# Where the vector engine takes the fourth modulation vector, relative to the paired-head attention of the first block

A Trainium2 kernel in raw Bass, reviewed for correctness before it was run.

## The reference

~~~python
import jax, jax.numpy as jnp
from jax import lax
import numpy as np
import math
D_MODEL = 2048
BATCH = 1
SEQ = 256
DEPTH = 2
CHUNK = 64
QBLOCK = 128
N_A_LAYERS = DEPTH // 2
N_B_LAYERS = DEPTH - N_A_LAYERS
EXPAND = 2
W_A = EXPAND * D_MODEL
POOL_WINDOWS = (2, 4, 8, 16)
N_POOL_GROUPS = len(POOL_WINDOWS)
G_A = W_A // N_POOL_GROUPS
N_HEADS = 16
QK_NOPE = 128
QK_ROPE = 64
QK_HEAD = QK_NOPE + QK_ROPE
V_HEAD = 128
KV_LORA = 512
Q_LORA = 512
W_B = N_HEADS * V_HEAD
ROPE_THETA = 10000.0
EPS = 1e-6
def rmsnorm(x, g):
    x32 = x.astype(jnp.float32)
    r = x32 * lax.rsqrt(jnp.mean(x32 * x32, axis=-1, keepdims=True) + EPS)
    return (r * g.astype(jnp.float32)).astype(x.dtype)
def rope_tables(positions):
    inv = ROPE_THETA ** (-jnp.arange(0, QK_ROPE, 2, dtype=jnp.float32) / QK_ROPE)
    ang = positions.astype(jnp.float32)[..., None] * inv
    return jnp.cos(ang), jnp.sin(ang)
def apply_rope(t, cos, sin):
    c = cos[:, :, None, :].astype(t.dtype)
    s = sin[:, :, None, :].astype(t.dtype)
    t1, t2 = t[..., : QK_ROPE // 2], t[..., QK_ROPE // 2:]
    return jnp.concatenate([t1 * c - t2 * s, t2 * c + t1 * s], axis=-1)
def qk_norm_rope(t, g, cos, sin):
    t = rmsnorm(t, g)
    return jnp.concatenate([t[..., :QK_NOPE], apply_rope(t[..., QK_NOPE:], cos, sin)], axis=-1)
def causal_mean_pool(u, w):
    B, S, C = u.shape
    u32 = u.astype(jnp.float32)
    c0 = jnp.concatenate([jnp.zeros((B, 1, C), jnp.float32), jnp.cumsum(u32, axis=1)], axis=1)
    padded = jnp.pad(c0, ((0, 0), (w - 1, 0), (0, 0)))
    window_sum = c0[:, 1:] - padded[:, :S]
    count = jnp.minimum(jnp.arange(1, S + 1, dtype=jnp.float32), float(w))
    return (window_sum / count[None, :, None]).astype(u.dtype)
def pool_mixer_layer(x, norm_g, w_in, w_group, scale, w_out):
    B, S, _ = x.shape
    h = rmsnorm(x, norm_g)
    proj = h @ w_in
    u, gate = proj[..., :W_A], proj[..., W_A:]
    u = u.reshape(B, S, N_POOL_GROUPS, G_A)
    pooled = jnp.stack(
        [causal_mean_pool(u[:, :, gi], w) - u[:, :, gi] for gi, w in enumerate(POOL_WINDOWS)],
        axis=2)
    y = jnp.einsum('bsgc,gcd->bsgd', pooled, w_group).reshape(B, S, W_A) * scale
    y = y * jax.nn.silu(gate)
    return x + y @ w_out
def shared_kv(x, kv_norm_g, kv_w_a, kv_latent_g, kv_w_b, k_norm_g, cos, sin):
    B, S, _ = x.shape
    h = rmsnorm(x, kv_norm_g)
    ckv = h @ kv_w_a
    c, k_rope = ckv[..., :KV_LORA], ckv[..., KV_LORA:]
    c = rmsnorm(c, kv_latent_g)
    kv = (c @ kv_w_b).reshape(B, S, N_HEADS, QK_NOPE + V_HEAD)
    k_nope, v = kv[..., :QK_NOPE], kv[..., QK_NOPE:]
    k_rope = jnp.broadcast_to(k_rope[:, :, None, :], (B, S, N_HEADS, QK_ROPE))
    k = qk_norm_rope(jnp.concatenate([k_nope, k_rope], axis=-1), k_norm_g, cos, sin)
    return k, v
def chunk_causal_attention(q, k, v):
    S = q.shape[1]
    scale = QK_HEAD ** -0.5
    outs = []
    for i in range(S // QBLOCK):
        q0, k_end = i * QBLOCK, (i + 1) * QBLOCK
        s = jnp.einsum('bqhd,bkhd->bhqk', q[:, q0:k_end], k[:, :k_end],
                       preferred_element_type=jnp.float32) * scale
        q_chunk = (q0 + jnp.arange(QBLOCK)) // CHUNK
        k_chunk = jnp.arange(k_end) // CHUNK
        mask = k_chunk[None, :] <= q_chunk[:, None]
        s = jnp.where(mask[None, None], s, -1e30)
        p = jax.nn.softmax(s, axis=-1).astype(v.dtype)
        outs.append(jnp.einsum('bhqk,bkhd->bqhd', p, v[:, :k_end]))
    return jnp.concatenate(outs, axis=1)
def mla_layer(x, k, v, norm_g, w_in, q_latent_g, w_q_b, q_norm_g, w_out, cos, sin):
    B, S, _ = x.shape
    h = rmsnorm(x, norm_g)
    proj = h @ w_in
    q_lat, gate = proj[..., :Q_LORA], proj[..., Q_LORA:]
    q = (rmsnorm(q_lat, q_latent_g) @ w_q_b).reshape(B, S, N_HEADS, QK_HEAD)
    q = qk_norm_rope(q, q_norm_g, cos, sin)
    o = chunk_causal_attention(q, k, v).reshape(B, S, W_B)
    return x + (o * jax.nn.silu(gate)) @ w_out
def first_inputs(seed: int = 0) -> dict:
    key = jax.random.key(seed)
    ks = jax.random.split(key, 24)
    f32 = jnp.float32
    def w(k, shape, fan_in):
        return jax.random.normal(k, shape, f32) * (fan_in ** -0.5)
    def gain(k, shape):
        return 1.0 + 0.02 * jax.random.normal(k, shape, f32)
    x = jax.random.normal(ks[0], (BATCH, SEQ, D_MODEL), f32)
    offsets = jax.random.randint(ks[1], (BATCH,), 0, 64, dtype=jnp.int32) * CHUNK
    positions = (offsets[:, None] + jnp.arange(SEQ, dtype=jnp.int32)[None, :]).astype(jnp.int32)
    return {
        "x": x,
        "positions": positions,
        "a_norm_g": gain(ks[2], (N_A_LAYERS, D_MODEL)),
        "a_w_in": w(ks[3], (N_A_LAYERS, D_MODEL, 2 * W_A), D_MODEL),
        "a_w_group": w(ks[4], (N_A_LAYERS, N_POOL_GROUPS, G_A, G_A), G_A),
        "a_scale": gain(ks[5], (N_A_LAYERS, W_A)),
        "a_w_out": w(ks[6], (N_A_LAYERS, W_A, D_MODEL), W_A),
        "kv_norm_g": gain(ks[7], (D_MODEL,)),
        "kv_w_a": w(ks[8], (D_MODEL, KV_LORA + QK_ROPE), D_MODEL),
        "kv_latent_g": gain(ks[9], (KV_LORA,)),
        "kv_w_b": w(ks[10], (KV_LORA, N_HEADS * (QK_NOPE + V_HEAD)), KV_LORA),
        "k_norm_g": gain(ks[11], (QK_HEAD,)),
        "b_norm_g": gain(ks[12], (N_B_LAYERS, D_MODEL)),
        "b_w_in": w(ks[13], (N_B_LAYERS, D_MODEL, Q_LORA + W_B), D_MODEL),
        "b_q_latent_g": gain(ks[14], (N_B_LAYERS, Q_LORA)),
        "b_w_q_b": w(ks[15], (N_B_LAYERS, Q_LORA, N_HEADS * QK_HEAD), Q_LORA),
        "b_q_norm_g": gain(ks[16], (N_B_LAYERS, QK_HEAD)),
        "b_w_out": w(ks[17], (N_B_LAYERS, W_B, D_MODEL), W_B),
    }
def first_block(x, positions, a_norm_g, a_w_in, a_w_group, a_scale, a_w_out,
              kv_norm_g, kv_w_a, kv_latent_g, kv_w_b, k_norm_g,
              b_norm_g, b_w_in, b_q_latent_g, b_w_q_b, b_q_norm_g, b_w_out):
    cos, sin = rope_tables(positions)
    k = v = None
    for layer in range(DEPTH):
        if layer < N_A_LAYERS:
            x = pool_mixer_layer(x, a_norm_g[layer], a_w_in[layer], a_w_group[layer],
                                 a_scale[layer], a_w_out[layer])
        else:
            if layer == N_A_LAYERS:
                k, v = shared_kv(x, kv_norm_g, kv_w_a, kv_latent_g, kv_w_b, k_norm_g, cos, sin)
            j = layer - N_A_LAYERS
            x = mla_layer(x, k, v, b_norm_g[j], b_w_in[j], b_q_latent_g[j], b_w_q_b[j],
                          b_q_norm_g[j], b_w_out[j], cos, sin)
    return x
DEPTH_2 = 1
HEAD_DIM = 64
A_HEADS = 16
A_KV_HEADS = 2
WINDOW = 128
BLOCK = 128
B_HEADS = 16
KV_RANK = 256
IDX_HEADS = 16
IDX_DIM = 64
TOPK_MAX = 256
NUM_BUCKETS = 32
MAX_DISTANCE = 128
D_FF = 5632
CONV_WIDTH = 3
NEG_INF = -1e30
IDX_SCALE = IDX_DIM ** -0.5 * IDX_HEADS ** -0.5
MIX_WIDTH = (A_HEADS + B_HEADS) * HEAD_DIM
A_Q = A_HEADS * HEAD_DIM
A_KV = A_KV_HEADS * HEAD_DIM
B_Q = B_HEADS * HEAD_DIM
I_Q = IDX_HEADS * IDX_DIM
IN_WIDTH = A_Q + 2 * A_KV + B_Q + KV_RANK + I_Q + IDX_DIM + IDX_HEADS
SPLIT_POINTS = (
    A_Q,
    A_Q + A_KV,
    A_Q + 2 * A_KV,
    A_Q + 2 * A_KV + B_Q,
    A_Q + 2 * A_KV + B_Q + KV_RANK,
    A_Q + 2 * A_KV + B_Q + KV_RANK + I_Q,
    A_Q + 2 * A_KV + B_Q + KV_RANK + I_Q + IDX_DIM,
)
def rms_norm(x, g):
    xf = x.astype(jnp.float32)
    y = xf * lax.rsqrt(jnp.mean(xf * xf, axis=-1, keepdims=True) + EPS)
    return (y * g.astype(jnp.float32)).astype(x.dtype)
def rel_bucket(dist):
    n = jnp.maximum(dist, 0)
    max_exact = NUM_BUCKETS // 2
    nf = jnp.maximum(n, 1).astype(jnp.float32)
    large = max_exact + (jnp.log(nf / max_exact) / math.log(MAX_DISTANCE / max_exact)
                         * (NUM_BUCKETS - max_exact)).astype(jnp.int32)
    large = jnp.minimum(large, NUM_BUCKETS - 1)
    return jnp.where(n < max_exact, n, large)
def swa_attention(q, k, v, sinks, rel_table):
    Bsz, T, H, D = q.shape
    nblk = T // BLOCK
    G = H // A_KV_HEADS
    qb = q.reshape(Bsz, nblk, BLOCK, A_KV_HEADS, G, D)
    pad = ((0, 0), (BLOCK, 0), (0, 0), (0, 0))
    kp = jnp.pad(k, pad).reshape(Bsz, nblk + 1, BLOCK, A_KV_HEADS, D)
    vp = jnp.pad(v, pad).reshape(Bsz, nblk + 1, BLOCK, A_KV_HEADS, D)
    kb = jnp.concatenate([kp[:, :-1], kp[:, 1:]], axis=2)
    vb = jnp.concatenate([vp[:, :-1], vp[:, 1:]], axis=2)
    s = jnp.einsum('bnqkgd,bnskd->bnkgqs', qb, kb).astype(jnp.float32) * (D ** -0.5)
    i = jnp.arange(BLOCK, dtype=jnp.int32)[:, None]
    j = jnp.arange(2 * BLOCK, dtype=jnp.int32)[None, :]
    dist = i + BLOCK - j
    in_window = (dist >= 0) & (dist < WINDOW)
    key_pos = jnp.arange(nblk, dtype=jnp.int32)[:, None, None] * BLOCK - BLOCK + j[None]
    valid = in_window[None] & (key_pos >= 0)
    bias = jnp.transpose(rel_table[rel_bucket(dist)], (2, 0, 1))
    bias = bias.reshape(A_KV_HEADS, G, BLOCK, 2 * BLOCK).astype(jnp.float32)
    s = jnp.where(valid[None, :, None, None], s + bias[None, None], NEG_INF)
    sink = sinks.astype(jnp.float32).reshape(A_KV_HEADS, G)[None, None, :, :, None, None]
    m = jnp.maximum(jnp.max(s, axis=-1, keepdims=True), sink)
    e = jnp.exp(s - m)
    p = e / (jnp.sum(e, axis=-1, keepdims=True) + jnp.exp(sink - m))
    o = jnp.einsum('bnkgqs,bnskd->bnqkgd', p.astype(v.dtype), vb)
    return o.reshape(Bsz, T, H * D)
def dsa_attention(q, c_kv, w_uk, w_uv, q_idx, k_idx, w_idx, rel_table):
    Bsz, T, H, D = q.shape
    nblk = T // BLOCK
    topk = min(TOPK_MAX, T // 4)
    scale = D ** -0.5
    key_pos = jnp.arange(T, dtype=jnp.int32)
    def one_block(blk):
        start = blk * BLOCK
        qpos = start + jnp.arange(BLOCK, dtype=jnp.int32)
        qi = lax.dynamic_slice_in_dim(q_idx, start, BLOCK, axis=1)
        wi = lax.dynamic_slice_in_dim(w_idx, start, BLOCK, axis=1)
        qb = lax.dynamic_slice_in_dim(q, start, BLOCK, axis=1)
        dots = jnp.einsum('bqhd,bsd->bqhs', qi, k_idx).astype(jnp.float32)
        index_score = jnp.einsum('bqh,bqhs->bqs', wi.astype(jnp.float32),
                                 jax.nn.relu(dots)) * IDX_SCALE
        causal = key_pos[None, :] <= qpos[:, None]
        index_score = jnp.where(causal[None], index_score, NEG_INF)
        _, sel = lax.top_k(index_score, topk)
        c_sel = jax.vmap(lambda ck, ix: ck[ix])(c_kv, sel)
        q_lat = jnp.einsum('bqhd,hrd->bqhr', qb, w_uk)
        s = jnp.einsum('bqhr,bqkr->bqhk', q_lat, c_sel).astype(jnp.float32) * scale
        dist = qpos[None, :, None] - sel
        bias = jnp.moveaxis(rel_table[rel_bucket(dist)], -1, 2).astype(jnp.float32)
        s = jnp.where((dist >= 0)[:, :, None, :], s + bias, NEG_INF)
        p = jax.nn.softmax(s, axis=-1).astype(c_sel.dtype)
        o_lat = jnp.einsum('bqhk,bqkr->bqhr', p, c_sel)
        o = jnp.einsum('bqhr,hrd->bqhd', o_lat, w_uv)
        return o.reshape(Bsz, BLOCK, H * D)
    out = lax.map(one_block, jnp.arange(nblk, dtype=jnp.int32))
    return jnp.transpose(out, (1, 0, 2, 3)).reshape(Bsz, T, H * D)
def conv_ffn(h, w_up, conv_w, conv_b, w_down):
    u, g = jnp.split(h @ w_up, 2, axis=-1)
    u = lax.conv_general_dilated(
        u, conv_w[:, None, :], window_strides=(1,), padding=((CONV_WIDTH - 1, 0),),
        dimension_numbers=('NWC', 'WIO', 'NWC'), feature_group_count=D_FF) + conv_b
    return (jax.nn.silu(u) * g) @ w_down
def second_inputs(seed: int = 0) -> dict:
    key = jax.random.key(seed)
    ks = jax.random.split(key, 20)
    f32 = jnp.float32
    nrm = lambda k, shape, s: jax.random.normal(k, shape, f32) * s
    return {
        "x": nrm(ks[0], (BATCH, SEQ, D_MODEL), 1.0),
        "c": nrm(ks[1], (BATCH, D_MODEL), 1.0),
        "w_mod": nrm(ks[2], (DEPTH_2, D_MODEL, 6 * D_MODEL), D_MODEL ** -0.5),
        "b_mod": nrm(ks[3], (DEPTH_2, 6 * D_MODEL), 0.02),
        "norm_attn": 1.0 + nrm(ks[4], (DEPTH_2, D_MODEL), 0.02),
        "w_in": nrm(ks[5], (DEPTH_2, D_MODEL, IN_WIDTH), D_MODEL ** -0.5),
        "attn_sinks": nrm(ks[6], (DEPTH_2, A_HEADS), 0.5),
        "kv_norm": 1.0 + nrm(ks[7], (DEPTH_2, KV_RANK), 0.02),
        "w_uk": nrm(ks[8], (DEPTH_2, B_HEADS, KV_RANK, HEAD_DIM), KV_RANK ** -0.5),
        "w_uv": nrm(ks[9], (DEPTH_2, B_HEADS, KV_RANK, HEAD_DIM), KV_RANK ** -0.5),
        "rel_bias": nrm(ks[10], (NUM_BUCKETS, A_HEADS + B_HEADS), 0.3),
        "w_out": nrm(ks[11], (DEPTH_2, MIX_WIDTH, D_MODEL), MIX_WIDTH ** -0.5),
        "norm_ffn": 1.0 + nrm(ks[12], (DEPTH_2, D_MODEL), 0.02),
        "w_up": nrm(ks[13], (DEPTH_2, D_MODEL, 2 * D_FF), D_MODEL ** -0.5),
        "conv_w": nrm(ks[14], (DEPTH_2, CONV_WIDTH, D_FF), CONV_WIDTH ** -0.5),
        "conv_b": nrm(ks[15], (DEPTH_2, D_FF), 0.02),
        "w_down": nrm(ks[16], (DEPTH_2, D_FF, D_MODEL), D_FF ** -0.5),
        "norm_final": 1.0 + nrm(ks[17], (D_MODEL,), 0.02),
    }
def second_block(x, c, w_mod, b_mod, norm_attn, w_in, attn_sinks, kv_norm, w_uk, w_uv,
              rel_bias, w_out, norm_ffn, w_up, conv_w, conv_b, w_down, norm_final):
    Bsz, T, _ = x.shape
    rel_a = rel_bias[:, :A_HEADS]
    rel_b = rel_bias[:, A_HEADS:]
    c_act = jax.nn.silu(c)
    for l in range(DEPTH_2):
        mod = c_act @ w_mod[l] + b_mod[l]
        sh1, sc1, g1, sh2, sc2, g2 = [m[:, None, :] for m in jnp.split(mod, 6, axis=-1)]
        h = rms_norm(x, norm_attn[l]) * (1.0 + sc1) + sh1
        qa, ka, va, qb, ckv, qi, ki, wi = jnp.split(h @ w_in[l], SPLIT_POINTS, axis=-1)
        qa = qa.reshape(Bsz, T, A_HEADS, HEAD_DIM)
        ka = ka.reshape(Bsz, T, A_KV_HEADS, HEAD_DIM)
        va = va.reshape(Bsz, T, A_KV_HEADS, HEAD_DIM)
        qb = qb.reshape(Bsz, T, B_HEADS, HEAD_DIM)
        ckv = rms_norm(ckv, kv_norm[l])
        qi = qi.reshape(Bsz, T, IDX_HEADS, IDX_DIM)
        out_a = swa_attention(qa, ka, va, attn_sinks[l], rel_a)
        out_b = dsa_attention(qb, ckv, w_uk[l], w_uv[l], qi, ki, wi, rel_b)
        mix = jnp.concatenate([out_a, out_b], axis=-1) @ w_out[l]
        x = x + g1 * mix
        h = rms_norm(x, norm_ffn[l]) * (1.0 + sc2) + sh2
        x = x + g2 * conv_ffn(h, w_up[l], conv_w[l], conv_b[l], w_down[l])
    return rms_norm(x, norm_final)
def setup_inputs(seed=0):
    out = dict(first_inputs(seed))
    for name, value in second_inputs(seed + 1).items():
        if name != "x":
            out[name + "_2"] = value
    return out
def reference(
    x, positions, a_norm_g, a_w_in, a_w_group, a_scale, a_w_out, kv_norm_g, kv_w_a, kv_latent_g,
    kv_w_b, k_norm_g, b_norm_g, b_w_in, b_q_latent_g, b_w_q_b, b_q_norm_g, b_w_out, c_2,
    w_mod_2, b_mod_2, norm_attn_2, w_in_2, attn_sinks_2, kv_norm_2, w_uk_2, w_uv_2, rel_bias_2,
    w_out_2, norm_ffn_2, w_up_2, conv_w_2, conv_b_2, w_down_2, norm_final_2,
):
    x = first_block(
        x, positions, a_norm_g, a_w_in, a_w_group, a_scale, a_w_out, kv_norm_g, kv_w_a,
        kv_latent_g, kv_w_b, k_norm_g, b_norm_g, b_w_in, b_q_latent_g, b_w_q_b, b_q_norm_g,
        b_w_out,
    )
    return second_block(
        x, c_2, w_mod_2, b_mod_2, norm_attn_2, w_in_2, attn_sinks_2, kv_norm_2, w_uk_2, w_uv_2,
        rel_bias_2, w_out_2, norm_ffn_2, w_up_2, conv_w_2, conv_b_2, w_down_2, norm_final_2,
    )
_drawn_inputs = setup_inputs
def setup_inputs(seed=0):
    import zlib
    import numpy as np
    out = dict(_drawn_inputs(seed))
    spreads = {}
    factors = {'a_norm_g': 3.294,
     'a_scale': 4.562,
     'kv_norm_g': 8.0,
     'kv_latent_g': 8.0,
     'k_norm_g': 8.0,
     'b_norm_g': 8.0,
     'b_q_latent_g': 8.0,
     'b_q_norm_g': 8.0,
     'norm_attn_2': 17.196,
     'attn_sinks_2': 64.0,
     'kv_norm_2': 64.0,
     'norm_ffn_2': 33.792,
     'conv_b_2': 62.104,
     'norm_final_2': 7.812,
     'b_mod_2': 3.54,
     'rel_bias_2': 8.0}
    for name, (base, spread) in spreads.items():
        noise = np.random.default_rng([zlib.crc32(name.encode()), seed]).standard_normal(out[name].shape)
        drawn = base * np.exp(spread * noise) if base else spread * noise
        out[name] = __import__('jax').numpy.asarray(drawn.astype(out[name].dtype))
    for name, factor in factors.items():
        out[name] = (out[name] * factor).astype(out[name].dtype)
    return out
~~~

## The kernel before

This version deadlocked:

~~~text
DeadlockException: Deadlock detected!
simulate(): machine quiescent with 49 timeline(s) still parked — deadlock:
  core 0 I-16061: parked on DeviceAcquire { device: Engine { engine: PE, component: WAIT_STAGE }, role: OTHER, parts: DeviceParts { mask: 65535, mode: 0 } }
  core 0 I-16061: parked on SemWait { wait: SyncWait { sync_type: semaphore, id: 147, ant_name: Some("mod_ready"), wait_mode: sem_ge_imm, wait_value: Some(5), wait_reg: None }, receive_overhead_ns: 29 }
  core 0 I-16062: parked on DeviceAcquire { device: Engine { engine: PE, component: WAIT_STAGE }, role: OTHER, parts: DeviceParts { mask: 65535, mode: 0 } }
  core 0 I-16063: parked on DeviceAcquire { device: Engine { engine: PE, component: WAIT_STAGE }, role: OTHER, parts: DeviceParts { mask: 65535, mode: 0 } }
  core 0 I-16064: parked on DeviceAcquire { device: Engine { engine: PE, component: WAIT_STAGE }, role: OTHER, parts: DeviceParts { mask: 65535, mode: 0 } }
  core 0 I-16065: parked on DeviceAcquire { device: Engine { engine: PE, component: WAIT_STAGE }, role: OTHER, parts: DeviceParts { mask: 65535, mode: 0 } }
  core 0 I-16066: parked on DeviceAcquire { device: Engine { engine: PE, component: WAIT_STAGE }, role: OTHER, parts: DeviceParts { mask: 65535, mode: 0 } }
  core 0 I-16067: parked on DeviceAcquire { device: Engine { engine: PE, component: WAIT_STAGE }, role: OTHER, parts: DeviceParts { mask: 65535, mode: 0 } }
[cut]
~~~

Parts that the change does not touch are left out, as marked.

~~~python
from contextlib import ExitStack
import numpy as np
import concourse.bass as bass
from concourse import mybir
F32 = mybir.dt.float32
F32R = mybir.dt.float32r
I32 = mybir.dt.int32
ALU = mybir.AluOpType
ACT = mybir.ActivationFunctionType
AX = mybir.AxisListType
P = 128
TOK = 256
HALVES = TOK // P
D = 2048
KD = D // P
EPS = 1e-6
NEG = -1e30
POOL_WINDOWS = (2, 4, 8, 16)
GROUPS = len(POOL_WINDOWS)
W_A = 2 * D
G_A = W_A // GROUPS
PAD = max(POOL_WINDOWS)
HEADS = 16
NOPE, ROPE, VD, LORA = 128, 64, 128, 512
QK = NOPE + ROPE
CHUNK = 64
PAIRS = HEADS // 2
HD = 64
TILES = HEADS * HD // P
RANK = 256
TOPK = 64
WINDOW = 128
BUCKETS = 32
DFF = 5632
KF = DFF // P
FBLOCKS = DFF // 512
IDX_SCALE = HD ** -0.5 * HEADS ** -0.5
COL_QA, COL_KA, COL_VA, COL_QB, COL_C, COL_QI, COL_KW = 0, 1024, 1152, 1280, 2304, 2560, 3584
KW = HD + HEADS
T_KA, T_VA, T_QB, T_C, T_QI = COL_KA // P, COL_VA // P, COL_QB // P, COL_C // P, COL_QI // P
PROJ = COL_KW // P
N_VEC = 17
RING = 4
AHEAD = 3
SLAB_K = 2
SLAB_N = 512
SLAB = SLAB_K * SLAB_N
SC = P + TOK
V_A_NORM, V_A_SCALE, V_KV_NORM, V_KV_LAT, V_B_NORM, V_Q_LAT = 0, 16, 48, 64, 68, 84
V_NORM_ATTN, V_C, V_KV_NORM2, V_KN, V_QN, V_KR, V_QR, V_KRS, V_QRS = 88, 104, 120, 122, 123, 124, 125, 126, 127
V_BMOD, V_NORM_FFN, V_NORM_FIN, V_CONV, V_CONVB = 128, 224, 240, 256, 256 + 3 * KF
V_ROWS = V_CONVB + KF
TWO_PI_A = 6.28125
TWO_PI_B = float(np.float32(np.round((2 * np.pi - TWO_PI_A) * 2 ** 21) / 2 ** 21))
TWO_PI_C = float(2 * np.pi - TWO_PI_A - TWO_PI_B)
ROUND = 1.5 * 2 ** 23
PI_CLAMP = 3.1415925
def constants():
# ... lines 59 to 70 left out
    parts["rcount"] = np.tile(np.concatenate([1 / np.minimum(t + 1, w) for w in POOL_WINDOWS])[None], (P, 1))
    parts["rwindow"] = np.tile(np.array([1 / w for w in POOL_WINDOWS])[None], (P, 1))
    parts["inv_freq"] = np.tile(np.float32(10000.0) ** (-np.arange(0, ROPE, 2, dtype=np.float32) / np.float32(ROPE)), 4)[:, None]
# ... lines 74 to 87 left out
SB_END = 229344
LOW, MOD_AT, W_AT, MID, H_AT, FAR = 16512, 73824, 82048, 114816, 148288, 181056
MOD_RING = 3
MOD_RAW_AT = SB_END - MOD_RING * 4096
GROUP_AT = [0] + [40 + 56 * g for g in range(GROUPS)]
MOD_TILES = 2 * KD
KV_AT, PAIRS_AT, OUT_AT, IN2_AT, MIX_AT, FF_AT = 224, 273, 305, 337, 399, 431
MOD_PACE = ((4, 0), (64, 32), (70, 32), (124, 64), (130, 64), (184, 96), (190, 96), (206, 106), (241, 106), (269, 128),
            (279, 128), (333, 160), (343, 160), (383, 192))
MOD_HELD = 106
# ... lines 98 to 117 left out
def two_block_kernel(nc, t, out, cols):
    fixed = ExitStack()
    with fixed:
# ... lines 121 to 128 left out
        def sem(name):
            return fixed.enter_context(nc.semaphore(name))
# ... lines 131 to 165 left out
        acc = [fixed.enter_context(nc.psum_tensor(f"acc{s}", [P, 4, TOK], F32)) for s in range(2)]
        sums = fixed.enter_context(nc.psum_tensor("sums", [P, 2, 512], F32))
        side = fixed.enter_context(nc.psum_tensor("side", [P, 2, 512], F32))
        rms_sum, lat_sum = sums[:, 0, 0:TOK], sums[:, 1, 0:TOK]
        acc_banks = [a[:, :, :].rearrange("p (b j) t -> p b (j t)", b=2) for a in acc]
        bias_lines = nc.dram_tensor("bias_lines", [2 * HEADS, P, SC], F32)
# ... lines 172 to 825 left out
        def _(dve):
# ... lines 827 to 913 left out
                        for n in range(2):
                            last = dve.scalar_tensor_tensor(lo[:, c + n, :], part(j)[:, n, :], mod[:, shift, c + n:c + n + 1],
                                                            f32(hi[:, c + n, :]), ALU.add, ALU.subtract)
                    last.then_inc(h_lo_ready, 1)
                return scaled, low
            def norm(first, gain, shift=None, inv=rms_inv[:, :]):
                scaled, low = norm_parts(first, gain, shift, inv)
                scaled(0)
                scaled(1)
                for j in range(KD // 2):
                    low(j)
                    if j + 2 < KD // 2:
                        scaled(j + 2)
            sq_adds, squares = Count(), Count()
            def add_squares(m):
                if m >= 2:
                    dve.wait_ge(sq_added, sq_adds.value())
                dve.wait_ge(sq_ready, squares.value(m + 1))
                sq_adds.step()
                dve.tensor_tensor(tmp[0][:, :, :], tmp[0][:, :, :], tmp[1][:, :, :], ALU.add).then_inc(sq_added, 1)
            dve.wait_ge(vec_turned, 1)
            dve.tensor_copy(vec[:, :], side[:, 0, 0:V_ROWS]).then_inc(vec_ready, 1)
            norms.step()
            dve.wait_ge(vec_ready, 1)
            dve.wait_ge(x_spread, 1)
            norm(0, lambda c: col(V_A_NORM + c), inv=rms_sum)
            split(RING - 1)
            link(dve.memset(csum[:, :, 0:PAD], 0.0))
            def add_product(n_slabs, m, scale=None):
                s = product(n_slabs)
                if scale is None:
                    taken(dve.tensor_tensor(xT[:, bass.ds(m, 4), :], acc[s][:, :, :], xT[:, bass.ds(m, 4), :], ALU.add))
                else:
                    for n in range(4):
                        x = flat(xT[:, bass.ds(m + n, 1), :])
                        last = dve.scalar_tensor_tensor(x, acc[s][:, n, :], mod[:, scale, bass.ds(m + n, 1)], x, ALU.mult, ALU.add)
                    taken(last)
            mods = Count()
            def take_mod(v):
                mods.step()
                dve.wait_ge(mod_summed, mods.value())
                m = flat(mod[:, bass.ds(v, 1), :])
                dve.tensor_tensor(m, side[:, 1, 0:KD], vec[:, bass.ds(v * KD + V_BMOD, KD)], ALU.add).then_inc(mod_ready, 1)
            dve.wait_ge(table_in, 16)
            dve.wait_ge(csilu_ready, 1)
            pools, ys = Count(), Count()
            def split_to(n):
                split(n - slabs.total())
            def pool(g, q):
                window = POOL_WINDOWS[g]
                s = product(8)
                for n in range(4):
                    last = dve.tensor_tensor_scan(csum[:, n, PAD:PAD + TOK], ones[:, :], acc[s][:, n, :], 0.0, ALU.mult, ALU.add)
                link(last)
                link(dve.tensor_tensor(tmp[q][:, :, :], csum[:, :, PAD:PAD + TOK], csum[:, :, PAD - window:PAD - window + TOK], ALU.subtract))
                rcount = tab("rcount", g * PAD, (g + 1) * PAD).unsqueeze(1).broadcast_to([P, 4, PAD])
                link(dve.tensor_tensor(first16[:, :, :], tmp[q][:, :, 0:PAD], rcount, ALU.mult))
                dve.tensor_tensor(first16[:, :, :], first16[:, :, :], acc[s][:, :, 0:PAD], ALU.subtract)
                dve.scalar_tensor_tensor(tmp[q][:, :, :], tmp[q][:, :, :], tab("rwindow", g, g + 1),
                                         acc[s][:, :, :], ALU.mult, ALU.subtract).then_inc(acc_taken[s], 1)
                dve.wait_ge(acc_taken[s], macros.turn(2, 2))
                macros.step()
                dve.tensor_copy(tmp[q][:, :, 0:PAD], first16[:, :, :]).then_inc(pool_ready, 1)
            def pooled_lo(q):
                pools.step()
                dve.wait_ge(pool_hi_ready, pools.value())
                c = slice(4 * q, 4 * q + 4)
                dve.tensor_tensor(pool_lo[:, c, :], tmp[q][:, :, :], f32(pool_hi[:, c, :]), ALU.subtract).then_inc(pool_lo_ready, 1)
            def gate(g, q):
                s = product(4)
                for n in range(4):
                    last = dve.scalar_tensor_tensor(tmp[q][:, n, :], acc[s][:, n, :], col(V_A_SCALE + 8 * g + 4 * q + n),
                                                    gate_a[:, 4 * q + n, :], ALU.mult, ALU.mult)
                taken(last)
            def y_low(q):
                ys.step()
                dve.wait_ge(y_hi_ready, ys.value())
                c = slice(4 * q, 4 * q + 4)
                dve.tensor_tensor(y_lo[:, c, :], tmp[q][:, :, :], f32(y_hi[:, c, :]), ALU.subtract).then_inc(y_lo_ready, 1)
            def gated(g):
                at = GROUP_AT[g + 1]
                split_to(at)
                for _ in range(2):
                    done.step(8)
                    dve.wait_ge(acc_taken[macros.slot(2)], macros.turn(2, 2))
                    macros.step()
                gate(g, 0)
                split_to(at + 2)
                y_low(0)
                split_to(at + 4)
                gate(g, 1)
                split_to(at + 6)
                y_low(1)
            for g in range(GROUPS):
                at = GROUP_AT[g]
                split_to(at + 12)
                pool(g, 0)
                split_to(at + 16)
                pooled_lo(0)
                split_to(at + 20)
                pool(g, 1)
                split_to(at + 24)
                pooled_lo(1)
                if g:
                    for m in range(4):
                        split_to(at + 24 + 4 * m)
                        add_product(4, 4 * m)
                        if (g, m) in ((1, 3), (2, 3)):
                            take_mod(g - 1)
                gated(g)
            def added():
                by = macros.total() - 1
                dve.wait_ge(acc_taken[by % 2], by // 2 + 2)
            scaled, low = norm_parts(8, lambda c: col(V_KV_NORM + c), inv=None, hi=hk_hi, lo=hk_lo)
            dve.wait_ge(y_lo_ready, ys.value())
            for m in range(4):
                split_to(GROUP_AT[GROUPS] + 8 + 4 * m)
                if m == 0:
                    take_mod(2)
                add_product(4, 4 * m)
                added()
                scaled(2 * m)
                scaled(2 * m + 1)
                split(1)
                low(2 * m)
                split(1)
                low(2 * m + 1)
            scaled, low = norm_parts(16, lambda c: col(V_B_NORM + c), inv=None)
            scaled(0)
            scaled(1)
            for j in range(KD // 2):
                low(j)
                if j + 2 < KD // 2:
                    scaled(j + 2)
                if j < 6:
                    split(1)
            sq_adds.step(3)
            squares.step(4)
            norm_root()
            inv4 = rms_inv[:, :].unsqueeze(1).broadcast_to([P, 4, TOK])
            def latent(a, k, gain, hi, lo, src=None, inv=lat_inv):
                lats.step()
                dve.wait_ge(lat_std, lats.value())
                link(dve.reciprocal(inv[:, :], rms_std[:, :]))
                for n in range(k):
                    last = dve.scalar_tensor_tensor(a[:, n, :], (src or (lambda n: a[:, n, :]))(n), col(gain + n),
                                                    inv[:, :], ALU.mult, ALU.mult)
                last.then_inc(lat_norm, 1)
                dve.wait_ge(lat_hi_ready, lats.value())
                dve.tensor_tensor(lo[:, :, :], a[:, 0:k, :], f32(hi[:, :, :]), ALU.subtract).then_inc(lat_lo_ready, 1)
            s = product(8)
            taken(dve.tensor_tensor(kq[0][:, :, :], acc[s][:, :, :], inv4, ALU.mult))
            split(1)
            s = product(1)
            taken(dve.tensor_tensor(kr_raw[0:ROPE, :], acc[s][0:ROPE, 0, :], rms_inv[0:ROPE, :], ALU.mult))
            split(2)
            latent(kq[0], 4, V_KV_LAT, c_hi, c_lo)
            split(6)
            dve.wait_ge(lat_lo_ready, 1)
            s = product(8)
            taken(dve.tensor_tensor(kq[0][:, :, :], acc[s][:, :, :], inv4, ALU.mult))
            def rope_angles():
                dve.wait_ge(pos_in, 16)
                link(dve.tensor_copy(angle[2], pos[:, :]))
                link(dve.tensor_scalar(angle[2], angle[2], tab("inv_freq"), None, ALU.mult))
                for n, quarter in ((0, 0.0), (1, 0.25)):
                    link(dve.tensor_scalar(angle[3], angle[2], float(1 / (2 * np.pi)), quarter, ALU.mult, ALU.add))
                    link(dve.tensor_scalar(angle[3], angle[3], ROUND, None, ALU.add))
                    link(dve.tensor_scalar(angle[3], angle[3], -ROUND, None, ALU.add))
                    link(dve.scalar_tensor_tensor(angle[n], angle[3], -TWO_PI_A, angle[2], ALU.mult, ALU.add))
                    link(dve.scalar_tensor_tensor(angle[n], angle[3], -TWO_PI_B, angle[n], ALU.mult, ALU.add))
                    link(dve.scalar_tensor_tensor(angle[n], angle[3], -TWO_PI_C, angle[n], ALU.mult, ALU.add))
                    link(dve.tensor_scalar(angle[n], angle[n], quarter * float(2 * np.pi), None, ALU.add))
                    last = dve.tensor_scalar(angle[n], angle[n], PI_CLAMP, -PI_CLAMP, ALU.min, ALU.max)
                    if n == 0:
                        link(last)
                last.then_inc(angle_ready, 1)
            def rope_keys():
                dve.wait_ge(trig_ready, 1)
                link(dve.tensor_scalar(sin[:, :], sin[:, :], tab("rope_sign"), None, ALU.mult))
                dve.wait_ge(kr_ready, 1)
                dve.scalar_tensor_tensor(kr_rot[:, :], kr_raw[:, :], col(V_KR), cos[:, :], ALU.mult, ALU.mult)
                link(dve.scalar_tensor_tensor(kr_swap[:, :], kr_swap[:, :], col(V_KRS), sin[:, :], ALU.mult, ALU.mult))
                dve.tensor_tensor(kr_rot[:, :], kr_rot[:, :], kr_swap[:, :], ALU.add).then_inc(kr_done, 1)
            dve.wait_ge(line_sum, 1)
            dve.tensor_copy(lines[:, :], side[0:2 * HEADS, 1, 0:SC]).then_inc(line_ready, 1)
            for m in range(4):
                split(8 if m < 3 else 6)
                if m == 3:
                    split_queries(2)
                if m == 1:
                    rope_angles()
                if m == 2:
                    rope_keys()
                s = product(8)
                if m >= 2:
                    dve.wait_ge(gate_ready, m - 1)
                taken(dve.tensor_tensor(tmp[m % 2][:, :, :], acc[s][:, :, :], inv4, ALU.mult))
            latent(kq[0], 4, V_Q_LAT, q_hi, q_lo)
            dve.wait_ge(lat_lo_ready, 2)
            dve.scalar_tensor_tensor(gain1[:, :], mod[:, 1, :], 1.0, col(V_NORM_ATTN, KD), ALU.add, ALU.mult)
            pairs, heads = Count(), Count()
            def m_take_q(slot):
                pairs.step()
                dve.wait_ge(m_swapped, pairs.value())
                s = product(2)
                dve.tensor_scalar(kq[slot][:, 2:4, :], acc[s][:, 0:2, :], col(V_QN), None, ALU.mult)
                taken(dve.scalar_tensor_tensor(qr[slot][:, :], acc[s][:, 2, :], col(V_QR), cos[:, :], ALU.mult, ALU.mult))
                link(dve.scalar_tensor_tensor(qr_swap[:, :], qr_swap[:, :], col(V_QRS), sin[:, :], ALU.mult, ALU.mult))
                dve.tensor_tensor(qr[slot][:, :], qr[slot][:, :], qr_swap[:, :], ALU.add).then_inc(m_qk, 1)
            def m_take_k(slot):
                dve.wait_ge(m_ksq, pairs.value(1))
                s = product(2)
                taken(dve.tensor_scalar(kq[slot][:, 0:2, :], acc[s][:, 0:2, :], col(V_KN), None, ALU.mult))
                sq = tmp[0][0:ROPE, 0:2, :]
                dve.tensor_tensor(sq, sq, kr_sq[:, :].unsqueeze(1).broadcast_to([ROPE, 2, TOK]), ALU.add).then_inc(m_folded, 1)
            def m_reciprocals():
                dve.wait_ge(m_std, pairs.value())
                dve.reciprocal(m_rinv[:, :], m_root[:, :]).then_inc(m_recip, 1)
            def row_max(mx, pr):
                dve.tensor_reduce(mx[:, 0, :], pr[:, :, 0:P], AX.X, ALU.max)
                link(dve.tensor_reduce(mx[:, 1, :], pr[:, :, P:SC], AX.X, ALU.max))
            def scale_rows(pr, inv):
                dve.tensor_tensor(pr[:, :, 0:P], pr[:, :, 0:P], inv[:, 0, :].unsqueeze(2).broadcast_to([P, 2, P]), ALU.mult)
                return dve.tensor_tensor(pr[:, :, P:SC], pr[:, :, P:SC], inv[:, 1, :].unsqueeze(2).broadcast_to([P, 2, TOK]), ALU.mult)
            def m_soft():
                heads.step()
                dve.wait_ge(m_score, heads.value())
                dve.wait_ge(m_kinv_ready, heads.value())
                for e in range(2):
                    for half, (lo, n) in enumerate(((0, P), (P, TOK))):
                        last = dve.scalar_tensor_tensor(m_prob[:, e, lo:lo + n], side[:, e, lo:lo + n], m_rinv[:, 4 + 2 * e + half:5 + 2 * e + half],
                                                        m_kinv[:, e * TOK:e * TOK + n], ALU.mult, ALU.mult)
                link(last)
                link(dve.tensor_tensor(m_prob[:, :, :], m_prob[:, :, :], tab("chunk_mask").unsqueeze(1).broadcast_to([P, 2, SC]), ALU.add))
                row_max(m_max, m_prob)
                dve.tensor_scalar(m_neg[:, :, :], m_max[:, :, :], -1.0, None, ALU.mult).then_inc(m_max_ready, 1)
            def m_scale():
                dve.wait_ge(m_exp, heads.value())
                link(dve.reciprocal(m_inv[:, :, :], m_sum[:, :, :]))
                scale_rows(m_prob, m_inv).then_inc(m_prob_ready, 1)
            outs = Count()
            def m_gate(p):
                outs.step()
                dve.wait_ge(m_pv, outs.value(2))
                dve.tensor_tensor(flat(m_out[:, :, :]), sums[:, 0, :], flat(gate_b[:, bass.ds(p * 2, 2), :]), ALU.mult)\
                    .then_inc(m_out_ready, 1)
            def m_low(p):
                dve.wait_ge(m_mix_hi, outs.value())
                dve.tensor_tensor(h_lo[:, bass.ds(p * 2, 2), :], m_out[:, :, :], f32(h_hi[:, bass.ds(p * 2, 2), :]), ALU.subtract)\
                    .then_inc(mix_lo, 1)
            m_take_k(0)
            split(2)
            m_take_q(0)
            split_queries(2)
            m_reciprocals()
            split(2)
            m_take_k(1)
            m_soft()
            m_scale()
            for i in range(PAIRS // 2 - 1):
                for a in range(2):
                    m_take_q(1 - a)
                    split_queries(2)
                    m_reciprocals()
                    split(2)
                    m_take_k(a)
                    m_gate(i * 2 + a)
                    m_soft()
                    m_scale()
                    m_low(i * 2 + a)
            m_take_q(1)
            take_mod(3)
            split(2)
            m_reciprocals()
            m_gate(PAIRS - 2)
            m_low(PAIRS - 2)
            m_soft()
            m_scale()
            split(3)
            dve.wait_ge(mix_lo, PAIRS - 1)
            m_gate(PAIRS - 1)
            m_low(PAIRS - 1)
            split(1 + 4)
            for m in range(4):
                split_to(OUT_AT + 12 + 8 * m)
                add_product(8, 4 * m)
                if m in (1, 2):
                    split(2)
                    add_squares(m)
            squares.step(4)
            norm_root()
            norm(24, lambda c: gain1[:, c:c + 1], shift=0)
            take_mod(4)
            dve.scalar_tensor_tensor(gain2[:, :], mod[:, 4, :], 1.0, col(V_NORM_FFN, KD), ALU.add, ALU.mult)
            for i in range(3):
                split(16)
                done.step(16)
                macros.step(2)
            split(4)
            take_mod(5)
            latent(tmp[1], 2, V_KV_NORM2, lat_hi, lat_lo, src=lambda n: proj[:, T_C + n, :], inv=cos)
            split(4)
            dve.wait_ge(side_done, 1)
            dve.tensor_copy(flat(ka_dup[:, :, :]), side[:, 0, :])
            dve.tensor_copy(flat(va_tok[:, :, :]), side[:, 1, 0:TOK]).then_inc(side_taken, 1)
            split(2)
            done.step(8 + 2)
            macros.step(2)
            dve.wait_ge(side_done, 2)
            dve.tensor_copy(ki_dup[:, :], side[:, 1, 0:TOK])
            wi = sums[:, 0, 0:2 * P].rearrange("p (h n) -> p h n", h=2)
            dve.tensor_scalar(wi_tok[:, :, :], wi[:, :, HD:KW], IDX_SCALE, None, ALU.mult).then_inc(side_taken, 1)
            dve.wait_ge(sinks_in, 16)
            def attention(kind):
                sm = att[kind]
                def softmax(p):
                    dve.wait_ge(sm["score"], p + 1)
                    if p >= AHEAD:
                        dve.wait_ge(sm["turned"], p - AHEAD + 1)
                    a, sc = p % AHEAD, acc_banks[p % 2]
                    pr, heads = prob[a], slice(2 * p, 2 * p + 2)
                    dve.scalar_tensor_tensor(pr[:, :, 0:P], sc[:, :, 0:P], HD ** -0.5, bias[:, heads, P:TOK], ALU.mult, ALU.add)
                    link(dve.scalar_tensor_tensor(pr[:, :, P:SC], sc[:, :, P:SC], HD ** -0.5, bias[:, heads, :], ALU.mult, ALU.add))
                    if kind == 1:
                        link(dve.tensor_tensor(pr[:, :, :], pr[:, :, :], sel[:, :].unsqueeze(1).broadcast_to([P, 2, SC]), ALU.add))
                    row_max(a_max[a], pr)
                    if kind == 0:
                        sink = sinks[:, heads].unsqueeze(1).broadcast_to([P, 2, 2])
                        link(dve.tensor_tensor(a_max[a][:, :, :], a_max[a][:, :, :], sink, ALU.max))
                        dve.tensor_tensor(a_gap[a][:, :, :], sink, a_max[a][:, :, :], ALU.subtract)
                    dve.tensor_scalar(a_neg[a][:, :, :], a_max[a][:, :, :], -1.0, None, ALU.mult).then_inc(sm["max"], 1)
                def reciprocals(p):
                    a = p % AHEAD
                    dve.wait_ge(sm["exp"], p + 1)
                    if kind == 0:
                        link(dve.tensor_tensor(a_sum[a][:, :, :], a_sum[a][:, :, :], a_exp[a][:, :, :], ALU.add))
                    dve.reciprocal(a_inv[a][:, :, :], a_sum[a][:, :, :]).then_inc(sm["inv"], 1)
                def mix_low(p):
                    dve.wait_ge(sm["mix_hi"], p + 1)
                    c = p + kind * TILES
                    dve.tensor_tensor(h_lo[:, c, :], sums[:, p % 2, 0:TOK], f32(h_hi[:, c, :]), ALU.subtract).then_inc(sm["mix_lo"], 1)
                dve.wait_ge(bias_ready, kind + 1)
                for step in range(TILES + 3):
                    if step < TILES:
                        softmax(step)
                    if 0 <= step - 1 < TILES:
                        reciprocals(step - 1)
                    if step - 3 >= 0:
                        mix_low(step - 3)
            attention(0)
            dve.tensor_copy(idx[:, 0:P], tab("causal_mask", P, TOK))
            link(dve.tensor_copy(idx[:, P:SC], tab("causal_mask")))
            halves = ((0, slice(0, P)), (1, slice(P, SC)))
            for p in range(TILES):
                dve.wait_ge(idx_relu, p + 1)
                for e in range(2):
                    for half, c in halves:
                        w = wi_tok[:, half, 2 * p + e:2 * p + e + 1]
                        last = dve.scalar_tensor_tensor(idx[:, c], prob[p % AHEAD][:, e, c], w, idx[:, c], ALU.mult, ALU.add)
                    if e == 0:
                        link(last)
                last.then_inc(idx_added, 1)
                dve.wait_ge(idx_added, p + 1)
            done.step(4)
            macros.step(4)
            link(dve.tensor_copy(idx_work[:, :], idx[:, :]))
            for r in range(TOPK // 8):
                for half, c in halves:
                    last = dve.max(top8[:, half, :], idx_work[:, c])
                link(last)
                if r < TOPK // 8 - 1:
                    for half, c in halves:
                        last = dve.match_replace(idx_work[:, c], top8[:, half, :], idx_work[:, c], -3e38)
                    link(last)
                split(1)
            add_product(4, 0, scale=2)
            cum, equal = prob[0][:, 0, :], prob[0][:, 1, :]
            for half, c in halves:
                thr = top8[:, half, 7:8]
                dve.tensor_scalar(idx_work[:, c], idx[:, c], thr, None, ALU.is_gt)
                last = dve.tensor_scalar(equal[:, c], idx[:, c], thr, None, ALU.is_equal)
            link(last)
            for half, c in halves:
                dve.tensor_reduce(quota[:, half:half + 1], idx_work[:, c], AX.X, ALU.add)
                last = dve.tensor_tensor_scan(cum[:, c], ones[:, 0:c.stop - c.start], equal[:, c], 0.0, ALU.mult, ALU.add)
            link(last)
            link(dve.tensor_scalar(quota[:, :], quota[:, :], -1.0, float(TOPK), ALU.mult, ALU.add))
            for half, c in halves:
                last = dve.scalar_tensor_tensor(sel[:, c], cum[:, c], quota[:, half:half + 1], equal[:, c], ALU.is_le, ALU.mult)
            link(last)
            link(dve.tensor_tensor(sel[:, :], sel[:, :], idx_work[:, :], ALU.add))
            link(dve.tensor_scalar(sel[:, :], sel[:, :], -1.0, -NEG, ALU.add, ALU.mult))
            for m in range(1, 4):
                split(4)
                add_product(4, 4 * m, scale=2)
            attention(1)
            for m in range(4):
                split_to(MIX_AT + 16 + 8 + 4 * m)
                add_product(4, 4 * m, scale=2)
                if m in (1, 2):
                    split(2)
                    add_squares(m)
            squares.step(4)
            norm_root()
            norm(32, lambda c: gain2[:, c:c + 1], shift=3)
            ffs = Count()
            def ff_conv(i):
                ffs.step()
                s = product(8)
                def tap(w, n):
                    return col(V_CONV + w * KF + i * 4 + n)
                for n in range(4):
                    last = dve.tensor_scalar(conv[:, n, :], acc[s][:, n, :], tap(2, n), col(V_CONVB + i * 4 + n), ALU.mult, ALU.add)
                link(last)
                for n in range(4):
                    last = dve.scalar_tensor_tensor(conv[:, n, 1:TOK], acc[s][:, n, 0:TOK - 1], tap(1, n), conv[:, n, 1:TOK], ALU.mult, ALU.add)
                link(last)
                for n in range(4):
                    last = dve.scalar_tensor_tensor(conv[:, n, 2:TOK], acc[s][:, n, 0:TOK - 2], tap(0, n), conv[:, n, 2:TOK], ALU.mult, ALU.add)
                taken(last)
            def ff_gate():
                s = product(8)
                dve.wait_ge(conv_silu_ready, ffs.value())
                taken(dve.tensor_tensor(f_raw[:, :, :], acc[s][:, :, :], conv_silu[:, :, :], ALU.mult))
            def ff_low(a):
                dve.wait_ge(f_hi_ready, ffs.value())
                dve.tensor_tensor(f_lo[a][:, :, :], f_raw[:, :, :], f32(f_hi[a][:, :, :]), ALU.subtract).then_inc(f_lo_ready, 1)
            for i in range(FBLOCKS):
                split_to(ff_at(i) + 12)
                ff_conv(i)
                split_to(ff_at(i) + 20)
                ff_gate()
                split_to(ff_at(i) + 21)
                ff_low(i % 2)
                if i:
                    for m in range(4):
                        split_to(ff_at(i) + 22 + 2 * m)
                        add_product(2, 4 * m, scale=5)
            split_to(FF_AT + 24 * FBLOCKS)
            dve.wait_ge(f_lo_ready, FBLOCKS)
            for m in range(4):
                add_product(2, 4 * m, scale=5)
                added()
                for n in range(4):
                    last = dve.tensor_scalar(x_gained[m][:, n, :], xT[:, 4 * m + n, :], col(V_NORM_FIN + 4 * m + n), None, ALU.mult)
                last.then_inc(fin_ready, 1)
                if m in (1, 2):
                    add_squares(m)
            norms.step()
            dve.wait_ge(std_ready, norms.value())
            dve.reciprocal(x_inv[:, :], x_ms[:, :]).then_inc(fin_inv, 1)
            dve.wait_ge(fin_inv, 1)
            for m in range(2):
                dve.wait_ge(y_copied, m + 1)
                for half in range(HALVES):
                    last = dve.tensor_scalar(y_tok[m][:, half, :], y_tok[m][:, half, :], x_inv[:, half:half + 1], None, ALU.mult)
                last.then_inc(y_scaled[m], 1)
            dve.wait_ge(fin_turned, 4)
            for half in range(HALVES):
                last = dve.tensor_scalar(y_tok[3][:, half, :], acc_banks[(macros.total() + 1) % 2][:, half, :], x_inv[:, half:half + 1], None, ALU.mult)
            last.then_inc(y_scaled[3], 1)
        @block.tensor
        def _(pe):
            slabs, macros, groups, h_groups, lats = (Count() for _ in range(5))
            pe.sem_inc(slab_used, RING)
            pe.sem_inc(m_pv, 2)
            ident = tab("ident")
            def mm(o, lhsT, rhs, start=False, stop=False):
                return pe.matmul(o, lhsT, rhs, start=start, stop=stop, skip_group_check=True)
            def w_slot(k, n):
                s = slabs.slot(RING)
                hi = w_hi[s][:, 0:k * n].rearrange("p (k n) -> p k n", k=k)
# ... lines 1387 to 1762 left out
INPUTS = ("x", "positions", "a_norm_g", "a_w_in", "a_w_group", "a_scale", "a_w_out", "kv_norm_g", "kv_w_a", "kv_latent_g",
# ... lines 1764 to 1766 left out
def kernel(**inputs):
# ... lines 1768 to 1773 left out
    dram = {name: nc.dram_tensor(f"in_{name}", a.shape, mybir.dt.from_np(a.dtype), kind="ExternalInput").ap()
            for name, a in arrays.items()}
    out = nc.dram_tensor("out_0", (1, TOK, D), F32, kind="ExternalOutput").ap()
# ... lines 1777 to 1780 left out
~~~

## The change

The six modulation vectors of the second block are computed in the background. Each is summed into `side[:, 1, 0:KD]`, and the vector engine adds the bias and stores it in `mod`. The change takes vector 3 as soon as the query latent is finished, before the paired-head loop, instead of near the end of that loop. That releases the `side` bank for the attention scores, so the tensor engine's wait on `mod_ready` can be met.

~~~diff
--- before.py
+++ after.py
@@ -1110,8 +1110,9 @@
                     dve.wait_ge(gate_ready, m - 1)
                 taken(dve.tensor_tensor(tmp[m % 2][:, :, :], acc[s][:, :, :], inv4, ALU.mult))
             latent(kq[0], 4, V_Q_LAT, q_hi, q_lo)
             dve.wait_ge(lat_lo_ready, 2)
+            take_mod(3)
             dve.scalar_tensor_tensor(gain1[:, :], mod[:, 1, :], 1.0, col(V_NORM_ATTN, KD), ALU.add, ALU.mult)
             pairs, heads = Count(), Count()
             def m_take_q(slot):
                 pairs.step()
@@ -1182,9 +1183,8 @@
                     m_soft()
                     m_scale()
                     m_low(i * 2 + a)
             m_take_q(1)
-            take_mod(3)
             split(2)
             m_reciprocals()
             m_gate(PAIRS - 2)
             m_low(PAIRS - 2)
~~~

## The check

The check is the build for the chip, then a run in the instruction-level simulator with its race detector on. The run must end, and the outputs must be finite and agree with the reference within bounds. The ways it can end:

A. it passes
B. a data race: two accesses to the same memory (SBUF, PSUM or DRAM) that nothing orders, a PSUM bank conflict among them
C. a semaphore race: a wait that different increments can meet, or an increment or clear that is not ordered with a wait and can change what the wait sees
D. deadlock or hang: instructions wait on each other for ever, whether the build finds the cycle, the simulator stops, or the run times out
E. NaN or inf turns up in an output or on the way
F. wrong values: finite, but they differ from the reference by more than the check allows
G. a read of memory that was never written or still holds another tile's data, or an access out of bounds
H. the build refuses the kernel: no space, an operand or instruction that the hardware rules do not allow, or a check of the builder such as low-precision accumulation
I. the chip stops the program with an error

## The review, before the run

**The old deadlock.** PE was parked on `mod_ready >= 5`. `take_mod` is the only visible incrementer, once per vector. `acc_taken` evidently starts with one credit, because `added()` waits for `by // 2 + 2`. If `mod_ready` does too, 5 means that vectors 0 to 3 are taken.

`m_soft` reads scores from `side[:, e, ...]`, both banks, so PE must not write scores while vector 3 lies in `side[:, 1, 0:KD]`. With `take_mod(3)` after the pair loop, DVE waited for scores while PE waited for the take. Moving the take ahead of `m_take_k(0)` breaks that cycle. The credit is inferred. Without it, 5 would mean `take_mod(4)`, and the move would not help.

**Can DVE now block at the new place?** `take_mod(3)` waits for `mod_summed >= 4`.
- `MOD_PACE` brings vector 3 to 128 tiles at slab 269.
- By this line the visible splits reach about slab 275, plus two query slabs. `latent(kq[0], 4, V_Q_LAT, ...)` and its `lat_lo_ready` are also finished.
- PE can therefore reach `PAIRS_AT = 273` and sum the vector. Only a PE sum placed after a step that needs `m_take_k(0)` would hang; that code is hidden.

**Order of takes.** The order is still 0, 1, 2, 3, 4, 5, so `mods` and the index `v` agree.

**Safe around the edit.**
- `take_mod(3)` writes `mod[:, 3, :]` while `gain1` reads `mod[:, 1, :]`. The bytes are disjoint, and vector 1 was taken far earlier.
- The first DVE reader of `mod[:, 3]` is `norm(32, ..., shift=3)`, long after.
- The line copy from `side[..., 1, ...]` precedes the new take in DVE order and signals `line_ready`.
- `kq[0]` is still protected by `dve.wait_ge(lat_lo_ready, 2)` before `m_take_k(0)`.
- Vector 4 reaches 160 tiles at slab 333, and DVE splits reach 341 before `norm(24, ...)`. Vector 5 ends at 383, and its take comes near split 393. Both look reachable.
- Shapes, dtypes and arithmetic are unchanged by the move.

**Least trusted place.** Once the pair loop can finish, DVE reaches code that the deadlocked run never executed:

`take_mod(4)`
`dve.scalar_tensor_tensor(gain2[:, :], mod[:, 4, :], 1.0, col(V_NORM_FFN, KD), ALU.add, ALU.mult)`

`take_mod` ends with `dve.tensor_tensor(m, ...).then_inc(mod_ready, 1)`. It neither links that instruction nor waits on `mod_ready`. The next DVE instruction reads the same 16 columns of `mod[:, 4, :]`. The increment exists, but DVE does not consume it before the read. Nothing but program order separates write and read.

The Trainium skill, "VectorE: DVE Perf Modes", says the drain does not make a same-engine read after write safe, and reports stale reads without a semaphore.

The rest of the DVE code follows that rule:
- The dependent chains in `rope_angles`, `pool`, `m_soft` and the top-k selection use `link(...)`.
- `vec_ready`, `sq_added`, `idx_added` and `fin_inv` are waited on by DVE itself, which also increments them.
- `lat_lo_ready` is waited on even before a buffer is rewritten.

Other takes have no adjacent reader. `gain1` reads vector 1 much later, and vectors 2, 3 and 5 are consumed after many cross-engine waits. `take_mod(4)` followed by `gain2` is the visible exception. `dve.wait_ge(mod_ready, ...)` with the matching count would close it. The race detector should report the access on `mod`.

**Numerics.** If the race were tolerated, nothing in the change alters values.

Chances: A 17%, B 54%, C 3%, D 18%, E 1%, F 4%, G 2%, H 1%, I 0%.
Forecast: B

## The result

The version failed with a data race.

~~~text
RaceCondition: Single-core race (core 0)
READ(mod_62) without proper synchronization with prior op WRITE(mod_62) which is DVE instruction #985, but this READ is only synchronized with DVE instructions through #980.
Prior Instruction I-6954 : DVE TensorTensor wait:S[mod_summed]>=5 out=[dt.float32@mod_62_set+64:[[96, 128], [1, 16]]] in=[dt.float32@side_set+512:[[1024, 128], [1, 16]], dt.float32@vec_57_set+192:[[432, 128], [1, 16]]] op=AluOpType.add  update:S[mod_ready]++1
Current Instruction I-6955 : DVE TensorScalarPtr out=[dt.float32@gain2_64_set:[[16, 128], [1, 16]]] in=[dt.float32@mod_62_set+64:[[96, 128], [1, 16]], 1, dt.float32@vec_57_set+224:[[432, 128], [1, 16]]] op0=AluOpType.add reverse0=False op1=AluOpType.mult reverse1=False apply_transpose=False is_tensor_scalar_addr=False is_scalar_tensor_tensor=True is_tensor_tensor_scan=False negate_second_output=False 
~~~

## The repair

A later version passed the same check. Against the failing version:

~~~diff
--- before.py
+++ after.py
@@ -1199,18 +1199,19 @@
                 split_to(OUT_AT + 12 + 8 * m)
                 add_product(8, 4 * m)
                 if m in (1, 2):
                     split(2)
                     add_squares(m)
             squares.step(4)
             norm_root()
             norm(24, lambda c: gain1[:, c:c + 1], shift=0)
             take_mod(4)
+            dve.wait_ge(mod_ready, 6)
             dve.scalar_tensor_tensor(gain2[:, :], mod[:, 4, :], 1.0, col(V_NORM_FFN, KD), ALU.add, ALU.mult)
             for i in range(3):
                 split(16)
                 done.step(16)
                 macros.step(2)
             split(4)
             take_mod(5)
             latent(tmp[1], 2, V_KV_NORM2, lat_hi, lat_lo, src=lambda n: proj[:, T_C + n, :], inv=cos)
             split(4)
~~~

## Why

**The fault.** `take_mod(v)` ends with `dve.tensor_tensor(m, side[:, 1, 0:KD], vec[...], ALU.add).then_inc(mod_ready, 1)`. The increment announces completion, but the function does not make the vector engine wait for it. The next vector instruction after the fifth take is:

`take_mod(4)`
`dve.scalar_tensor_tensor(gain2[:, :], mod[:, 4, :], 1.0, col(V_NORM_FFN, KD), ALU.add, ALU.mult)`

It reads the 16 columns that the take has just been told to write.

**Matching the message to the code.** I-6954 waits on `mod_summed` for 5, so it is the fifth take, `take_mod(4)`.
- Its output starts at element 64 of `mod`, which is 4 × 16, the row of vector 4.
- Its `vec` input starts at 192, which is `4 * KD + V_BMOD` = 64 + 128.
- I-6955 reads `mod` from the same element 64, and `vec` from 224, which is `V_NORM_FFN`. It writes `gain2`.

The printed line of I-6955 carries no wait. By the tool's account the write is DVE instruction #985, while the read is synchronized with DVE instructions only through #980. Issue order between these two vector instructions does not count as synchronization for this check. The wait on `mod_summed` inside the take orders the sum before the take; it says nothing of the take's own write.

**What the change did.** The two lines that race are untouched by the change. Before it, `take_mod(3)` stood after the loop over the pairs, and `take_mod(4)` stood further on still. The deadlock report shows a PE instruction parked on `mod_ready` for 5. The repair's `dve.wait_ge(mod_ready, 6)` directly follows the fifth take and precedes the sixth, and the repaired version ends and passes the race detector. Its end needs at least one increment besides those of the takes, and a second one would have let the wait pass after four takes. So the semaphore receives one such increment by then, which the parts shown do not contain. If that increment is an initial credit, 5 means four takes, and the deadlocked run never reached `take_mod(4)`. Moving `take_mod(3)` ahead of the loop let execution get as far as a race that was already in the text.

**The repair.** It is one line, `dve.wait_ge(mod_ready, 6)`, between the take and the read. With the one extra increment, 6 is reached only when all five takes have completed, and the sixth take lies behind the wait on the same engine. The value is therefore exact. This is a cure and not a silenced check: the read is held until the write it needs has landed. The diff contains nothing else, so the moved `take_mod(3)` stays, and the passing run shows that it does not deadlock there.

**Not settled.** Where the extra increment of `mod_ready` is made, and where PE waits for 5, lie in lines left out. Which instructions lie between #980 and #985 is not counted out here. No run shows whether the unsynchronized read would have returned stale values.

## On a chip

Harm on a chip is likely, though no chip run is shown: the Trainium skill's page "VectorE: DVE Perf Modes" reports measured stale reads between consecutive Vector instructions with no semaphore, including the tail of a tile the previous instruction wrote. Here the whole operand is 16 fp32 columns, so some or all of `mod[:, 4, :]` could be read before it lands. `gain2` would then be wrong, and through `norm(32, lambda c: gain2[:, c:c + 1], shift=3)` so would the feed-forward input, with no error raised.

## The review in hindsight

The forecast was right, in the letter, the pair of instructions and the buffer. The deciding step was to look past the moved line to code that the deadlocked run could not have executed, and to ask there whether each `take_mod` has a reader directly behind it: "The increment exists, but DVE does not consume it before the read."

The comparison with the rest of the engine's code supported it, since `vec_ready`, `idx_added` and `fin_inv` are waited on by DVE although DVE itself increments them. Listing the other takes then isolated `take_mod(4)` as the exception.

The credit of one on `mod_ready`, marked as inferred, agrees with the repair's value of 6. The remedy the review named, a `dve.wait_ge(mod_ready, ...)` with the matching count, is the one that was used.

## What to carry to other kernels

When a change removes a deadlock, review the code behind the old stopping point as if it were new, because the deadlocked run did not check it. In a helper that ends with `.then_inc(...)`, see who waits: an increment that only another engine consumes does not protect a read by the next instruction on the same engine when that engine waits for nothing in between. Check each call site for a reader that no wait separates from the write, the next instruction first, and count every increment of the semaphore, initial ones included, before choosing the wait value.
